# A change to a kernel

A Trainium2 kernel in raw Bass. Each change is traced through the code before it is run; then its result is given, and at the end why.

## The inputs

From the reference program:

~~~python
D_MODEL = 1024
BATCH = 1
SEQ = 256
DEPTH = 1
N_MIXERS = 2
ATT_HEADS = 8
ATT_HEAD_DIM = D_MODEL // ATT_HEADS
MOBA_BLOCK = 256
MOBA_TOPK = 3
MOBA_QUERY_CHUNK = 32
MLSTM_HEADS = 8
MLSTM_DV = D_MODEL // MLSTM_HEADS
MLSTM_DQK = MLSTM_DV // 2
MLSTM_CHUNK = 64
GATE_SOFTCAP = 15.0
D_FF = 4 * D_MODEL
RMS_EPS = 1e-6
N_ATTN_LAYERS = (DEPTH + N_MIXERS - 1) // N_MIXERS
N_MLSTM_LAYERS = DEPTH // N_MIXERS
DEPTH_2 = 2
CHUNK = 64
Q_BLOCK = 128
HEAD_DIM = 64
CONV_WIDTH = D_MODEL // 2
LRU_WIDTH = D_MODEL // 2
CONV_GROUPS = CONV_WIDTH // HEAD_DIM
LRU_HEADS = LRU_WIDTH // HEAD_DIM
SHORT_CONV_K = 3
LRU_CONV_K = 4
RG_C = 8.0
SB_HEADS = D_MODEL // HEAD_DIM
D_FF_2 = ((8 * D_MODEL // 3 + 255) // 256) * 256
N_MOD = 6
EPS = 1e-6
_drawn_inputs = setup_inputs
def setup_inputs(seed=0):
    out = dict(first_inputs(seed))
    for name, value in second_inputs(seed + 1).items():
        if name != "x":
            out[name + "_2"] = value
    return out
def setup_inputs(seed=0):
    import zlib
    import numpy as np
    out = dict(_drawn_inputs(seed))
    spreads = {}
    factors = {'l0_ada_b_2': 2.716,
     'l0_mix_norm_2': 8.0,
     'l0_conv_b_b_2': 64.0,
     'l0_rg_a_w_2': 3.487,
     'l0_rg_a_b_2': 64.0,
     'l0_rg_x_b_2': 64.0,
     'l0_ffn_norm_2': 64.0,
     'l1_ada_b_2': 4.141,
     'l1_mix_norm_2': 64.0,
     'l1_q_norm_2': 64.0,
     'l1_k_norm_2': 64.0,
     'l1_ffn_norm_2': 64.0,
     'l1_w_qkv_2': 2.669,
     'l1_w_out_2': 2.672}
    for name, (base, spread) in spreads.items():
        noise = np.random.default_rng([zlib.crc32(name.encode()), seed]).standard_normal(out[name].shape)
        drawn = base * np.exp(spread * noise) if base else spread * noise
        out[name] = __import__('jax').numpy.asarray(drawn.astype(out[name].dtype))
    for name, factor in factors.items():
        out[name] = (out[name] * factor).astype(out[name].dtype)
    return out
~~~

## The kernel

This version passes the check below. Parts that the changes do not touch are left out, as marked.

~~~python
from contextlib import ExitStack
import concourse.bass as bass
from concourse import mybir
F32 = mybir.dt.float32
F32R = mybir.dt.float32r
ALU = mybir.AluOpType
ACT = mybir.ActivationFunctionType
AX = mybir.AxisListType
P = 128
TOK = 256
NT = TOK // P
D = 1024
KB = D // P
CH = 512
# ... lines 15 to 66 left out
def block_program(nc, a, out):
    ctx = ExitStack()
    with ctx:
# ... lines 70 to 73 left out
        def sem(name):
            return ctx.enter_context(nc.semaphore(name))
# ... lines 76 to 87 left out
        gain = sb("gain", [P, 4, D])
# ... lines 89 to 91 left out
        ones = sb("ones", [P, P])
# ... lines 93 to 98 left out
        sums = sb("sums", [P, 2])
# ... lines 100 to 130 left out
        stick_keep, stick_left, stick_new = (gain[:, n, 0:2 * SC] for n in range(3))
# ... lines 132 to 135 left out
        xr = lru_buf(ada_raw[:, 2, 1024:2048])
        gate_r = lru_buf(scratch[:, 7168:8192])
        gate_i = lru_buf(scratch[:, 8192:9216])
        lru_b = lru_buf(scratch[:, 9216:10240])
        lru_a = lru_buf(xn_flat[:, 0:1024])
        lru_h = lru_buf(xn_flat[:, 1024:2048])
        hbuf = scratch[:, 0:1024].rearrange("p (b n) -> p b n", n=TOK)
        gbuf = scratch[:, 1024:2048].rearrange("p (b n) -> p b n", n=TOK)
        squares = scratch[:, 0:2048].rearrange("p (t n) -> p t n", t=NT)
        htok = scratch[:, 0:1024].rearrange("p (t n) -> p t n", t=NT)
        gtok = scratch[:, 1024:2048].rearrange("p (t n) -> p t n", t=NT)
        sg_h, sg_gate, sg_silu, sg_up = (scratch[:, n * CH:(n + 1) * CH].rearrange("p (b n) -> p b n", n=TOK)
                                         for n in range(4))
        acc = ps("acc", [P, 4, CH])
        ub = ps("ub", [P, 2, CH])
        tp = ps("tp", [P, 2, CH])
        o_bank = [acc[:, b, :] for b in range(4)] + [ub[:, 0, :], ub[:, 1, :], tp[:, 0, :], tp[:, 1, :]]
        def acc_tile(t):
            return acc[:, 2 * t:2 * t + 2, :].rearrange("p b n -> p (b n)")
        def hT_blocks(j):
            return slice(2 * (j % 2), 2 * (j % 2) + 2)
        last_h = aT_hi[:, 0:4, :], aT_lo[:, 0:4, :]
        def chunk_banks(ct):
            c = ct - T0["qkv2"]
            return tp[:, :, :] if c < 0 else acc[:, 2 * (c % 2):2 * (c % 2) + 2, :]
        def pair_out(p):
            bank = acc[:, p // 2, :] if p < 4 else ub[:, p // 2 - 2, :]
            return bank[:, (p % 2) * TOK:(p % 2 + 1) * TOK]
        def out_pairs(n):
            b = slice(2 * n, 2 * n + 2)
            if n < 2:
                return acc[:, n, :].rearrange("p (b n) -> p b n", n=TOK), hT_hi[:, b, :], hT_lo[:, b, :]
            return ub[:, n - 2, :].rearrange("p (b n) -> p b n", n=TOK), aT_hi[:, b, :], aT_lo[:, b, :]
        def sum_bank(m):
            if m in (18, 19):
                return acc[:, 2 + m % 2, :]
            if m < 8:
                return (tp[:, 1, :] if m < 4 else acc[:, 1, :], ub[:, 0, :], ub[:, 1, :], acc[:, 2, :])[m % 4]
            return (tp if m < 12 else ub)[:, m % 2, :]
        def flat(h):
            return h.rearrange("p b n -> p (b n)")
        apart = {2 * u + 1: tuple(flat(part) for part in pair) for u, pair in (
            (U_WO1 + 2, (hT_hi[:, :, :], hT_lo[:, :, :])),
            (U_WIN - 2, (aT_hi[:, 4:KB, :], aT_lo[:, 4:KB, :])),
            (U_WOUT0 + 2, (aT_hi[:, 4:KB, :], aT_lo[:, 4:KB, :])),
            (U_QKV2 - 1, (aT_hi[:, 4:KB, :], aT_lo[:, 4:KB, :])),
            (U_WOUT1 + 2, (aT_hi[:, 0:4, :], aT_lo[:, 0:4, :])))}
        before_in_slot = {v + SLOTS: v - SLOTS for v in apart}
        before_in_slot.update({2 * U_QKV2 + 1: 2 * U_QKV2 - 5, 2 * U_QKV2 + 3: 2 * U_QKV2 - 3})
        def slot_of(v):
            return (v + 2 * (v % 2) * (v > 2 * U_QKV2)) % SLOTS
        def rounded_part(v):
            return apart[v][0] if v in apart else w_hi[:, slot_of(v), :]
        def rest_part(v):
            return apart[v][1] if v in apart else w_lo[:, slot_of(v), :]
        hT_sums = flat(hT_hi[:, :, :]), flat(hT_lo[:, :, :])
        def ada_of(j, t):
            return 3 * (j % 2) + t
        def blocks_in(banks):
            return banks.rearrange("p a (b n) -> p a b n", n=TOK)
        def blocks_of(banks):
            return banks.rearrange("p a (b n) -> p b a n", n=TOK)
        NORMS_T = 3, 5
        def norm_banks(k, t):
            if k in NORMS_T:
                return [acc[:, 2 * t, :], acc[:, 2 * t + 1, :]]
            if k == 1:
                return [acc[:, 0, :], acc[:, 1, :]]
            if k == 2:
                return [tp[:, 0, :], tp[:, 1, :]]
            return [ub[:, 0, :], ub[:, 1, :]] if t else [tp[:, 0, :], tp[:, 1, :]]
# ... lines 207 to 212 stand in the diff
        hi_done = sem("hi_done")
        lo_done = sem("lo_done")
        w_used = sem("w_used")
        half_done = sem("half_done")
        tile0_first = sem("tile0_first")
        tile0_done = sem("tile0_done")
        tile1_gated = sem("tile1_gated")
        mix_loaded = [sem(f"mix_loaded{n}") for n in range(6)]
        mix_used = sem("mix_used")
        ada_loaded = [sem(f"ada_loaded{n}") for n in range(6)]
        ada_bias = sem("ada_bias")
        ada_used = sem("ada_used")
        ada_sum = sem("ada_sum")
        ada_out = sem("ada_out")
        ada_hi = sem("ada_hi")
        ada_lo = sem("ada_lo")
        ada_gain_done = sem("ada_gain_done")
        consts = sem("consts")
        pool_chain = sem("pool_chain")
        dve_chain = sem("dve_chain")
        act_chain = sem("act_chain")
        cols_T = sem("cols_T")
        cols_done = sem("cols_done")
        lam_exp = sem("lam_exp")
        lam_done = sem("lam_done")
        sq_done = sem("sq_done")
        sq_half = sem("sq_half")
        var_done = sem("var_done")
        x_half = sem("x_half")
        norm_scaled = sem("norm_scaled")
        rstd_done = sem("rstd_done")
        xn_done = sem("xn_done")
        nT_done = sem("nT_done")
        n_hi = sem("n_hi")
        n_lo = sem("n_lo")
        x_ready = sem("x_ready")
        chunk_a = sem("chunk_a")
        chunk_v = sem("chunk_v")
        cT0 = sem("cT0")
        cT1 = sem("cT1")
        cT_a = sem("cT_a")
        cT_v = sem("cT_v")
        v_a = sem("v_a")
        v_v = sem("v_v")
        qk_sq_done = sem("qk_sq_done")
        qk_ss_done = sem("qk_ss_done")
        qk_rstd_done = sem("qk_rstd_done")
        s_ready = sem("s_ready")
        s_max = sem("s_max")
        s_exp = sem("s_exp")
        s_norm = sem("s_norm")
        pT_ready = sem("pT_ready")
        pT_copied = sem("pT_copied")
        o_ready = sem("o_ready")
        o_hi = sem("o_hi")
        o_lo = sem("o_lo")
        new_sticks = sem("new_sticks")
        z_ready = sem("z_ready")
        z_masked = sem("z_masked")
        z_keep = sem("z_keep")
        z_beta = sem("z_beta")
        z_left = sem("z_left")
        z_w = sem("z_w")
        wT_ready = sem("wT_ready")
        wT_copied = sem("wT_copied")
        so_ready = sem("so_ready")
        so_hi = sem("so_hi")
        so_lo = sem("so_lo")
        act_h = sem("act_h")
        h_ready = sem("h_ready")
        g_rest = sem("g_rest")
# ... lines 284 to 319 left out
        gains = [a["norm_mix_pre"][0], a["norm_mix_post"][0], a["norm_ffn_pre"][0], a["norm_ffn_post"][0],
# ... lines 321 to 332 left out
        def _(sp):
# ... lines 334 to 369 left out
            def load_gain(n):
                sp.dma_start(gain[:, n % 4, :], gains[n].partition_broadcast(P)).then_inc(gain_loaded[n], 16)
# ... lines 372 to 393 left out
            for g, name in enumerate(("l0_rg_a_w_2", "l0_rg_x_w_2")):
                for e in range(2):
                    q = slice(LRU_HEAD * e, LRU_HEAD * (e + 1))
# ... lines 397 to 475 left out
            parts = [(t, slice(c * CH, (c + 1) * CH)) for t in range(NT) for c in range(2)]
# ... lines 477 to 481 left out
        def _(pool):
# ... lines 483 to 487 left out
            def start_sums(layer, third, dst=None):
                c = slice(third * UNIT, (third + 1) * UNIT)
# ... lines 490 to 507 left out
            pool.memset(ones[:, :], 1.0).then_inc(consts, 1)
# ... lines 509 to 550 left out
        def _(act):
# ... lines 552 to 555 left out
                act.wait_ge(act_chain, n_chain[0])
            def split_hi(u, i=None, per=0):
                if u >= U_END:
                    return
                for v in range(2 * u, 2 * u + 2):
                    split_part(v, i, per)
            def split_part(v, i=None, per=0):
                act.wait_ge(w_loaded[v % SLOTS], plus(16 * (v // SLOTS + 1), i, 16 * 2 * per // SLOTS))
                if v in before_in_slot:
                    act.wait_ge(w_used, before_in_slot[v] + 1)
                elif v >= SLOTS:
                    act.wait_ge(w_used, plus(v - SLOTS + 1, i, 2 * per))
                act.activation(rounded_part(v), w_raw[:, v % SLOTS, :], ACT.Copy).then_inc(hi_done, 1)
            def splits(u0, u1):
                for u in range(u0, u1):
                    split_hi(u)
            n_sq = [0]
            def row_square(t, src):
                n_sq[0] += 1
                act.activation(squares[:, t, :], src, ACT.Square, accum_out=sums[:, t:t + 1]).then_inc(sq_done, 1)
            def half_rstd(t, h, first):
                n_sq[0] += 1
                act.wait_ge(sq_done, n_sq[0])
                act.wait_ge(var_done, first)
                chained(act.activation(log_var[:, t:t + 1], half_sums[:, 2 * t + h:2 * t + h + 1], ACT.Ln,
                                       bias=var[:, t:t + 1]))
                act.activation(rstd[:, t:t + 1], log_var[:, t:t + 1], ACT.Exp, scale=-0.5).then_inc(rstd_done, 1)
            def half_square(t, h, src, done):
                act.activation(squares[:, t, h * CH:(h + 1) * CH], src, ACT.Square, scale=D ** -0.5,
                               accum_out=half_sums[:, 2 * t + h:2 * t + h + 1]).then_inc(done, 1)
            n_norm = [0]
            def norm(u, layer=None, parts=(0, 0, 0, 0)):
                k = n_norm[0]
                n_norm[0] += 1
                ada_parts(layer, parts[0], parts[1])
                for t in range(NT):
                    act.wait_ge(x_ready, 2 * (k - 1) + t + 1)
                    row_square(t, x[:, t, :])
                    if k == 4 or t == 1:
                        split_part(2 * u + 2 + t)
                    ada_parts(layer, parts[1 + t], parts[2 + t])
                    if t == 0:
                        norm_hi(k, 0)
                    if t == 0 and k in (3, 5):
                        split_part(2 * u + 2)
                norm_hi(k, 1)
            def norm_hi(k, t, groups=(0, 1)):
                for g in groups:
                    act.wait_ge(nT_done, 4 * k + 2 * t + g + 1)
                    act.activation(aT_hi[:, 4 * g:4 * g + 4, t * P:(t + 1) * P],
                                   norm_banks(k, t)[g].rearrange("p (b n) -> p b n", n=P), ACT.Copy).then_inc(n_hi, 1)
            def ada_parts(layer, n0, n1):
                for n in range(n0, n1):
                    c = ADA_ORDER[layer][n]
                    if layer and c == 10:
                        act.wait_ge(x_ready, 8)
                    act.wait_ge(ada_sum, 12 * layer + n + 1)
                    dst = mod[:, c * CH:(c + 1) * CH] if c < 10 else gate_ffn[:, (c - 10) * CH:(c - 9) * CH]
                    act.activation(dst, sum_bank(12 * layer + n), ACT.Copy).then_inc(ada_out, 1)
            def copy_chunk(u, bank, ct):
                act.wait_ge(w_used, parts_to(u + 2))
                if ct >= 2:
                    act.wait_ge(cT1, ct - 1)
                act.activation(tokbuf[:, ct % 2, 0, :], bank, ACT.Copy).then_inc(chunk_a, 1)
            def copy_features(u, bank, dst, b):
                act.wait_ge(w_used, parts_to(u + 2))
                act.activation(dst[:, b:b + 3:2, :], bank.rearrange("p (b n) -> p b n", n=TOK), ACT.Copy).then_inc(cT_a, 1)
            def copy_T(dst, ct, b, scale=1.0):
                act.wait_ge(cT0, ct + 1)
                act.activation(dst[:, b:b + 2, :], chunk_banks(ct)[:, 0, :].rearrange("p (b n) -> p b n", n=TOK),
                               ACT.Copy, scale=scale).then_inc(cT_a, 1)
# ... lines 627 to 633 stand in the diff
                act.wait_ge(consts, 1)
                for t in range(NT):
                    act.wait_ge(x_loaded[t], 16)
                    row_square(t, x[:, t, :])
                    act.wait_ge(sq_done, n_sq[0])
                    chained(act.activation(log_var[:, t:t + 1], sums[:, t:t + 1], ACT.Ln, scale=1.0 / D, bias=eps[:, 0:1]))
# ... lines 640 to 647 stand in the diff
                split_part(2 * u + 3)
            first_norm(U_QKV1)
            act.activation(ones_r[:, :], ones[:, :], ACT.Copy)
            def rounded(dst, src):
                act.activation(dst[0], src, ACT.Copy).then_inc(ada_hi, 1)
            for step, n in ATT_STEPS:
                if step == "H":
                    split_hi(U_QKV1 + n)
                elif step == "X":
                    act.wait_ge(cols_T, 1)
                    act.activation(cols[:, :, 0:N_ROWS], ub[:, 0, 0:64].rearrange("p (b r) -> p b r", r=16)[:, :, 0:N_ROWS],
                                   ACT.Copy).then_inc(cols_done, 1)
                    act.activation(silu_c[:, :], ub[:, 0, 64:64 + KB], ACT.Silu).then_inc(cols_done, 1)
                    act.wait_ge(cols_done, 1)
                    chained(act.activation(lam[:, 0, :], cols[:, :, R_LAMBDA], ACT.Abs))
                    act.preload_act_table_set("natural_log_exp_and_others")
                    act.activation(lam[:, 1, :], lam[:, 0, :], ACT.Exp, scale=-1.0).then_inc(lam_exp, 1)
                elif step == "E" and n == 0:
                    copy_chunk(U_QKV1, acc[:, 0, :], T0["qkv1"])
                elif step == "E" and n < 4:
                    copy_features(U_QKV1 + 2 * n, acc[:, 2 * (n % 2), :], qkT, 4 * QKV_CHUNKS[n])
                elif step == "E":
                    copy_v(U_QKV1 + 2 * n, n - 4)
                elif step == "T":
                    copy_T(qkT, T0["qkv1"], 4 * QKV_CHUNKS[n])
                elif step == "A":
                    act.wait_ge(s_max, n + 1)
                    r = n % 4
                    for t, lo, w in ((0, 0, P), (1, P, TOK)):
                        act.activation(prob[:, r, lo:lo + w], prob[:, r, lo:lo + w], ACT.Exp, scale=DH ** -0.5,
                                       bias=att_nmax[:, r, t:t + 1], accum_out=att_sum[:, r, t:t + 1]).then_inc(s_exp, 1)
                elif step == "W":
                    act.wait_ge(pT_ready, n + 1)
                    act.activation(probT[:, n, :], tp[:, n % 2, 0:SC], ACT.Copy).then_inc(pT_copied, 1)
                elif step == "V":
                    act.wait_ge(o_ready, n + 1)
                    act.activation(aT_hi[:, n, :], o_bank[n][:, 0:TOK], ACT.Copy).then_inc(o_hi, 1)
            def mlp_norm(u):
                n_norm[0] += 1
                act.wait_ge(tile0_first, 1)
                half_square(0, 0, acc[:, 0, :], sq_half)
                act.wait_ge(tile0_done, 1)
                half_square(0, 1, acc[:, 1, :], sq_done)
                half_rstd(0, 1, 1)
                act.wait_ge(w_used, parts_to(u - 1))
                half_square(1, 0, acc[:, 2, :], sq_half)
                act.wait_ge(x_half, 1)
                half_square(0, 0, x[:, 0, 0:CH], sq_half)
                act.wait_ge(x_ready, 1)
                half_square(0, 1, x[:, 0, CH:D], sq_done)
                half_rstd(0, 1, 3)
                act.wait_ge(post_scaled, 2)
                half_square(1, 1, acc[:, 3, :], sq_done)
                half_rstd(1, 1, 2)
                norm_hi(1, 0)
                split_part(2 * u + 2)
                split_part(2 * u + 3)
                act.wait_ge(x_half, 2)
                half_square(1, 0, x[:, 1, 0:CH], sq_half)
                act.wait_ge(x_ready, 2)
                half_square(1, 1, x[:, 1, CH:D], sq_done)
                half_rstd(1, 1, 4)
                ada_parts(0, 0, 2)
                norm_hi(1, 1)
            mlp_norm(U_MLP)
            def mlp_first(u):
                ada_parts(0, 2, 4)
                split_hi(u + 2)
                act.wait_ge(w_used, parts_to(u + 2))
                act.activation(gtok, tp[:, :, :], ACT.Relu).then_inc(act_h, 1)
                split_hi(u + 3)
                act.wait_ge(h_T, 1)
# ... lines 720 to 752 left out
            def win_norm(u):
# ... lines 754 to 769 left out
                norm_hi(2, 0)
# ... lines 771 to 778 left out
                norm_hi(2, 1)
# ... lines 780 to 936 left out
        def _(dve):
# ... lines 938 to 947 left out
            def split_part(v, i=None, per=0):
                dve.wait_ge(hi_done, hi_count(v, i, per))
                dve.tensor_tensor(rest_part(v), w_raw[:, v % SLOTS, :], rounded_part(v).bitcast(F32),
                                  ALU.subtract).then_inc(lo_done, 1)
# ... lines 952 to 959 left out
            def norm_rows(t, g, shift, out=0):
# ... lines 961 to 963 left out
                for g in range(2):
                    if out:
                        dve.wait_ge(ada_out, out + g + 1)
                    c = slice(g * CH, (g + 1) * CH)
                    dve.scalar_tensor_tensor(xn[:, t, c], src[:, c], rstd[:, t:t + 1], by[:, c], ALU.mult,
                                             op).then_inc(xn_done, 1)
            def norm_lo(t, q):
# ... lines 971 to 973 left out
                part = (slice(None), slice(4 * q, 4 * q + 4), slice(t * P, (t + 1) * P))
                bank_lo(aT_lo[part], aT_hi[part], norm_banks(k, t)[q].rearrange("p (b n) -> p b n", n=P)).then_inc(n_lo, 1)
            half = slice(0, CH), slice(CH, D)
# ... lines 977 to 1045 left out
            def columns(n):
                return slice(0, D) if n is None else slice(n * CH, (n + 1) * CH)
# ... lines 1048 to 1090 left out
                dve.wait_ge(tile0_first, n // 2 + 1)
                gated(0, g_mod, 0)
                if out:
                    split_part(2 * u_end + 1)
                dve.wait_ge(tile0_done, n + 1)
                gated(0, g_mod, 1).then_inc(x_ready, 1)
                dve.wait_ge(x_ready, 2 * n + 1)
                norm_scale(0, g)
                dve.wait_ge(w_used, parts_to(u_end - 1))
                gated(1, g_mod, 0)
                norm_rows(0, g, shift, out)
                if not out:
                    split_part(2 * u_end + 1)
                dve.wait_ge(w_used, parts_to(u_end))
                gated(1, g_mod, 1).then_inc(x_ready, 1)
                norm_lo(0, 0)
                if out:
                    norm_lo(0, 1)
                dve.wait_ge(x_ready, 2 * n + 2)
                if out:
                    norm_scale(1, g)
                else:
                    dve.tensor_tensor(xn[:, 1, 0:CH], x[:, 1, 0:CH], g[:, 0:CH], ALU.mult).then_inc(norm_scaled, 1)
                    norm_lo(0, 1)
                    dve.tensor_tensor(xn[:, 1, CH:D], x[:, 1, CH:D], g[:, CH:D], ALU.mult).then_inc(norm_scaled, 1)
                    dve.wait_ge(norm_scaled, 4)
                norm_rows(1, g, shift)
                split_part(2 * u_end + 2)
                norm_lo(1, 0)
                split_part(2 * u_end + 3)
                norm_lo(1, 1)
            def ada(slot, loads, third, col, before, i=None, per=0, step=0, src=None, dst=None):
                dve.wait_ge(ada_loaded[slot], plus(16 * loads, i, 16 * step))
                if before:
                    dve.wait_ge(ada_used, plus(before, i, per))
                part = mod[:, third * UNIT:(third + 1) * UNIT] if dst is None else dst
                dve.scalar_tensor_tensor(part, ada_slot[slot] if src is None else src, silu_c[:, bass.ds(col, 1)], part,
                                         ALU.mult, ALU.add).then_inc(ada_used, 1)
            def ada_mix(n):
                if n == 0:
                    dve.wait_ge(cols_done, 2)
                    dve.wait_ge(ada_bias, 16 * 3)
                dve.wait_ge(mix_loaded[n % 6], 16 * (n // 6 + 1))
                if n >= 2:
                    dve.wait_ge(mix_used, n - 1)
                part = mod[:, n % 2 * D:(n % 2 + 1) * D]
                dve.scalar_tensor_tensor(part, mix_slot[n % 6], silu_c[:, n // 2:n // 2 + 1], part,
                                         ALU.mult, ALU.add).then_inc(mix_used, 1)
            n_rests = [0]
            def rounded_rest(dst, src):
                n_rests[0] += 1
                dve.wait_ge(ada_hi, n_rests[0])
                dve.tensor_tensor(dst[1], src, dst[0].bitcast(F32), ALU.subtract).then_inc(ada_lo, 1)
            def ada_gain(layer, c, out):
                dve.wait_ge(ada_out, out)
                g = 4 + 2 * layer + (c == 4)
                dve.wait_ge(gain_loaded[g], 16)
                part = mod[:, c * D:(c + 1) * D]
                dve.scalar_tensor_tensor(part, part, 1.0, gain[:, g % 4, :], ALU.add, ALU.mult).then_inc(ada_gain_done, 1)
            def copy_chunk(u, bank, ct):
                dve.wait_ge(w_used, parts_to(u + 2))
                if ct >= 2:
                    dve.wait_ge(cT1, ct - 1)
                dve.tensor_copy(tokbuf[:, ct % 2, 1, :], bank).then_inc(chunk_v, 1)
            def copy_features(u, bank, dst, b):
                dve.wait_ge(w_used, parts_to(u + 2))
                dve.tensor_copy(dst[:, b + 1:b + 4:2, :], bank.rearrange("p (b n) -> p b n", n=TOK)).then_inc(cT_v, 1)
            def copy_T(dst, ct, b, scale=1.0):
                dve.wait_ge(cT1, ct + 1)
                dve.tensor_scalar(dst[:, b + 2:b + 4, :], chunk_banks(ct)[:, 1, :].rearrange("p (b n) -> p b n", n=TOK),
                                  scale, None, ALU.mult).then_inc(cT_v, 1)
# ... lines 1162 to 1167 stand in the diff
                for c in range(2):
                    dve.wait_ge(gain_spread, c + 1)
                    dve.scalar_tensor_tensor(xn[:, t, c * CH:(c + 1) * CH], x[:, t, c * CH:(c + 1) * CH], rstd[:, t:t + 1],
                                             acc[:, 2 + c, :], ALU.mult, ALU.mult).then_inc(xn_done, 1)
                if t == 0:
                    split_part(2 * U_QKV1)
                    norm_lo(0, 0)
                    split_part(2 * U_QKV1 + 1)
            norm_lo(0, 1)
            norm_lo(1, 0)
            norm_lo(1, 1)
            def lambda_columns():
                dve.wait_ge(lam_exp, 1)
                e, s, s2, q, m = (lam[:, n, :] for n in (1, 3, 4, 5, 6))
                chained(dve.tensor_scalar(lam[:, 2, :], e, 2.0, None, ALU.add))
                chained(dve.reciprocal(lam[:, 2, :], lam[:, 2, :]))
                chained(dve.tensor_tensor(s, e, lam[:, 2, :], ALU.mult))
                chained(dve.tensor_tensor(s2, s, s, ALU.mult))
                chained(dve.tensor_scalar(q, s2, 1.0 / 19.0, None, ALU.mult))
                for n in range(8, 0, -1):
                    chained(dve.scalar_tensor_tensor(q, q, 1.0 / (2 * n + 1), s2, ALU.add, ALU.mult))
                chained(dve.scalar_tensor_tensor(q, q, 1.0, s, ALU.add, ALU.mult))
                chained(dve.tensor_scalar(m, cols[:, :, R_LAMBDA], -1.0, 0.0, ALU.mult, ALU.max))
                chained(dve.scalar_tensor_tensor(q, q, 2.0, m, ALU.mult, ALU.add))
                chained(dve.tensor_scalar(lam[:, 8, :], q, RG_C, None, ALU.mult))
                dve.tensor_scalar(lam[:, 9, :], q, -RG_C, None, ALU.mult).then_inc(lam_done, 1)
            def att_max_of(h):
                r = h % 4
                dve.wait_ge(s_ready, h + 1)
                if h >= 4:
                    dve.wait_ge(pT_ready, h - 3)
                slope = 2.0 ** (-8.0 * (h + 1) / HEADS)
                chained(dve.scalar_tensor_tensor(prob[:, r, :], neg_dist[:, :], slope * DH ** 0.5, ub[:, h % 2, 0:SC],
                                                 ALU.mult, ALU.add))
                dve.reduce_max(att_max[:, r, 0:1], prob[:, r, 0:P], AX.X)
                chained(dve.reduce_max(att_max[:, r, 1:2], prob[:, r, P:SC], AX.X))
                dve.tensor_scalar(att_nmax[:, r, :], att_max[:, r, :], -DH ** -0.5, None, ALU.mult).then_inc(s_max, 1)
            def att_norm(h):
                r = h % 4
                dve.wait_ge(s_exp, 2 * h + 2)
                chained(dve.reciprocal(att_rsum[:, r, :], att_sum[:, r, :]))
                for t, lo, n in ((0, 0, P), (1, P, TOK)):
                    dve.tensor_scalar(prob[:, r, lo:lo + n], prob[:, r, lo:lo + n], att_rsum[:, r, t:t + 1], None,
                                      ALU.mult).then_inc(s_norm, 1)
            for step, n in ATT_STEPS:
                if step == "L":
                    split_lo(U_QKV1 + n)
                elif step == "J":
                    split_part(2 * U_QKV1 + n)
                elif step == "Y":
                    lambda_columns()
                elif step == "E" and n == 0:
                    copy_chunk(U_QKV1, acc[:, 1, :], T0["qkv1"])
                elif step == "E" and n < 4:
                    copy_features(U_QKV1 + 2 * n, acc[:, 2 * (n % 2) + 1, :], qkT, 4 * QKV_CHUNKS[n])
                elif step == "E":
                    copy_v(U_QKV1 + 2 * n, n - 4)
                elif step == "T":
                    copy_T(qkT, T0["qkv1"], 4 * QKV_CHUNKS[n])
                elif step == "S":
                    if n == 0:
                        dve.wait_ge(consts, 5)
                    att_max_of(n)
                elif step == "A":
                    att_norm(n)
                elif step == "G":
                    ada_mix(n)
                elif step == "V":
                    dve.wait_ge(o_hi, n + 1)
                    bank_lo(aT_lo[:, n, :], aT_hi[:, n, :], o_bank[n][:, 0:TOK]).then_inc(o_lo, 1)
            dve.wait_ge(gain_loaded[1], 16)
            dve.wait_ge(gain_loaded[2], 16)
            dve.wait_ge(mix_used, 16)
            mlp_norm(U_MLP, gain[:, 1, :], gain[:, 2, :])
            def ada_third(j, t, i=None):
                before = 3 * j - 2 + t if j > 1 else max(2 * j + t - 1, 0)
# ... lines 1244 to 1304 left out
            dve.wait_ge(gain_loaded[3], 16)
            dve.wait_ge(ada_gain_done, 1)
            win_norm(U_WIN, gain[:, 3, :], G_M, SH_M)
# ... lines 1308 to 1494 left out
        def _(pe):
            def part_ready(v, i=None, per=0):
                pe.wait_ge(lo_done, plus(v + 1, i, 2 * per))
            def project_tile(v, t, k, outp, op_hi, op_lo, start, stop):
                wh, wl, q = rounded_part(v), rest_part(v), slice(t * P, (t + 1) * P)
                for n in range(2):
                    c = slice(n * CH, (n + 1) * CH)
# ... lines 1502 to 1505 left out
            def project(u, h, bank, i=None, per=0, first=0, operand=None, lo_count=0, parts=(0, 1)):
                op_hi, op_lo = operand or (aT_hi[:, 4 * h:4 * h + 4, :], aT_lo[:, 4 * h:4 * h + 4, :])
                if lo_count:
                    for q in range(2):
                        part_ready(2 * u + q, i, per)
                        for t in range(NT):
                            for k in range(2 * q, 2 * q + 2):
                                c = slice((k % 2) * CH, (k % 2 + 1) * CH)
# ... lines 1514 to 1517 left out
                    for q in range(2):
                        for t in range(NT):
                            for k in range(2 * q, 2 * q + 2):
                                c = slice((k % 2) * CH, (k % 2 + 1) * CH)
# ... lines 1522 to 1531 left out
            def down_block(v, k, t, n, start, stop, lo=True, operand=(hT_hi, hT_lo)):
                wh, wl, q, c = rounded_part(v), rest_part(v), slice(t * P, (t + 1) * P), slice(n * CH, (n + 1) * CH)
# ... lines 1534 to 1600 left out
            def project_T(u, h, banks, i=None, per=0):
                for q in range(2):
                    v = 2 * u + q
                    part_ready(v, i, per)
                    for f in range(2):
                        outp = banks[f][:, h * TOK:(h + 1) * TOK]
                        for k in range(4):
                            c, b = slice(k * HALF + f * P, k * HALF + (f + 1) * P), 4 * q + k
# ... lines 1609 to 1613 left out
            def project_T_wide(u, banks, i=None, per=0):
                for q in range(2):
                    v = 2 * u + q
                    part_ready(v, i, per)
                    for k in range(4):
                        b = 4 * q + k
                        c = [slice(k * HALF + f * P, k * HALF + (f + 1) * P) for f in range(2)]
# ... lines 1621 to 1719 left out
                    products(t, 2, aT_hi, rest_part)
                pe.wait_ge(n_lo, 4)
                products(1, 2, aT_lo, rounded_part).then_inc(w_used, 1)
                pe.wait_ge(hi_done, hi_count(2 * u + 3))
                for t in range(NT):
                    products(t, 3, aT_hi, rounded_part)
                    products(t, 3, aT_lo, rounded_part)
                part_ready(2 * u + 3)
                for t in range(NT):
                    last = products(t, 3, aT_hi, rest_part, end=True)
                last.then_inc(w_used, 1)
            def no_sums():
                return None
            def hidden_T(h, out):
                n = h.shape[-1] // P
                for b in range(n):
                    for t in range(NT):
                        q = (b % 2) * TOK + t * P
                        last = pe.transpose(out[:, b // 2, q:q + P], h[:, t, b * P:(b + 1) * P], ident[:, :])
                last.then_inc(h_T, 1)
            def out_unit(u, order, n, operand=None, lo_count=0, parts=(0, 1)):
                c, h = order[n]
                project(u + n, h, lambda t: acc[:, 2 * t + c, :], first=order[0][1], operand=operand,
                        lo_count=lo_count, parts=parts)
            def out_last(u, order, lo_count=0, sums=()):
                v, h = 2 * u + 4, order[2][1]
                op_hi, op_lo = aT_hi[:, 4 * h:4 * h + 4, :], aT_lo[:, 4 * h:4 * h + 4, :]
                def tile(t, p):
                    return project_tile(v + p, t, 2 * (p % 2), acc[:, 2 * t + p // 2, :], op_hi, op_lo, False, p % 2 == 1)
                if lo_count:
                    for p, t in ((0, 0), (0, 1), (1, 0)):
                        part_ready(v + p)
                        for n in range(2):
                            for w in (rounded_part(v + p), rest_part(v + p)):
                                pe.matmul(acc[:, 2 * t, :], op_hi[:, 2 * p + n, t * P:(t + 1) * P],
                                          w[:, n * CH:(n + 1) * CH], start=False, stop=False)
                    pe.wait_ge(y_lo, lo_count)
                    for p, t in ((0, 0), (0, 1), (1, 0)):
                        for n in range(2):
                            last = pe.matmul(acc[:, 2 * t, :], op_lo[:, 2 * p + n, t * P:(t + 1) * P],
                                             rounded_part(v + p)[:, n * CH:(n + 1) * CH], start=False,
                                             stop=p == 1 and n == 1)
                        if t == 1:
                            last.then_inc(w_used, 1)
                    last.then_inc(tile0_first, 1)
                else:
                    part_ready(v)
                    tile(0, 0)
                    tile(1, 0).then_inc(w_used, 1)
                    part_ready(v + 1)
                    tile(0, 1).then_inc(tile0_first, 1)
                for p in (2, 3):
                    part_ready(v + p)
                    last = tile(0, p)
                last.then_inc(tile0_done, 1)
                if sums:
                    ada_sums(1, *sums)
                for p in (1, 2, 3):
                    tile(1, p).then_inc(w_used, 1)
            def chunk_T(ct, before):
                if before:
                    pe.wait_ge(cT_a, before)
                    pe.wait_ge(cT_v, before)
                par = ct % 2
                for g, done in enumerate((cT0, cT1)):
                    for b in range(2):
                        for t in range(NT):
                            last = pe.transpose(chunk_banks(ct)[:, g, b * TOK + t * P:b * TOK + (t + 1) * P],
                                                tokbuf[:, par, t, (2 * g + b) * P:(2 * g + b + 1) * P], ident[:, :])
                    last.then_inc(done, 1)
            pe.wait_ge(consts, 1)
# ... lines 1791 to 1802 stand in the diff
                pe.matmul(ub[:, h % 2, 0:P], q[:, 0:P], k[:, 0:P], start=True, stop=True)
                return pe.matmul(ub[:, h % 2, P:SC], q[:, P:TOK], k[:, :], start=True, stop=True)
            def weights_T(h, w):
                for n in range(3):
                    last = pe.transpose(tp[:, h % 2, n * P:(n + 1) * P], w[:, n * P:(n + 1) * P], ident[:, :])
                return last
            def weighted(o, wT, v0, v1):
                pe.matmul(o[:, 0:P], v0, wT[:, 0:P], start=True, stop=True)
                pe.matmul(o[:, P:TOK], v0, wT[:, P:2 * P], start=True, stop=False)
                return pe.matmul(o[:, P:TOK], v1, wT[:, 2 * P:SC], start=False, stop=True)
            weights = chunks = 0
            for step, n in ATT_STEPS:
                if step == "U" and 1 < n < 12:
                    c = n // 2
                    if c >= 2 and n % 2 == 0:
                        pe.wait_ge(cT_a, C0["qkv1"] + c - 1)
                        pe.wait_ge(cT_v, C0["qkv1"] + c - 1)
                    if 1 <= c < 4:
                        project_T(U_QKV1 + n, n % 2, [acc[:, 2 * (c % 2) + p, :] for p in range(2)])
                    else:
                        project(U_QKV1 + n, n % 2, lambda t: acc[:, 2 * (c % 2) + t, :])
                elif step == "U" and n >= 12:
                    pe.wait_ge(o_lo, 8 if n >= 14 else 4)
                    if n < 14:
                        out_unit(U_WO1, OUT_LO_FIRST, n - 12)
                    elif n == 14:
                        out_last(U_WO1, OUT_LO_FIRST)
                elif step == "X":
                    pe.wait_ge(rows_loaded, 16 * 7)
                    for b in range(LB):
                        pe.transpose(ub[:, 0, 16 * b:16 * b + N_ROWS], rows[:, b * P:(b + 1) * P], ident[0:N_ROWS, 0:N_ROWS])
                    pe.transpose(ub[:, 0, 64:64 + KB], c_rows[:, :], ident[0:KB, 0:KB]).then_inc(cols_T, 1)
                elif step == "T":
                    pe.wait_ge(chunk_a, T0["qkv1"] + 1)
                    pe.wait_ge(chunk_v, T0["qkv1"] + 1)
                    chunk_T(T0["qkv1"], C0["qkv1"])
                    chunks = n + 1
                elif step == "S":
                    if n == 0:
                        pe.wait_ge(cols_done, 2)
                    pe.wait_ge(cT_a, C0["qkv1"] + (4 if n >= HEADS // 2 else 2))
                    pe.wait_ge(cT_v, C0["qkv1"] + (4 if n >= HEADS // 2 else 2))
                    if n >= 2:
                        pe.wait_ge(s_max, n - 1)
                    scores(n, qkT[:, n, :], qkT[:, HEADS + n, :]).then_inc(s_ready, 1)
                elif step == "W":
                    pe.wait_ge(s_norm, 2 * n + 2)
                    pe.wait_ge(cT_a, C0["qkv1"] + chunks)
                    pe.wait_ge(cT_v, C0["qkv1"] + chunks)
                    if n >= 2:
                        pe.wait_ge(pT_copied, n - 1)
                    weights_T(n, prob[:, n % 4, :]).then_inc(pT_ready, 1)
                    weights = n + 1
                elif step == "V":
                    pe.wait_ge(v_a, 2)
                    pe.wait_ge(v_v, 2)
                    pe.wait_ge(pT_copied, HEADS if n >= 6 else n + 1)
                    if n >= 4:
                        pe.wait_ge(s_max, HEADS)
                    f = slice(n * DH, (n + 1) * DH)
                    weighted(o_bank[n][:, 0:TOK], probT[:, n, :], vtok[:, 0, f], vtok[:, 1, f]).then_inc(o_ready, 1)
            ub_banks = ub[:, 0, :], ub[:, 1, :]
            tp_banks = tp[:, 0, :], tp[:, 1, :]
            def rounded_sums(m, halves, n, of=(0, 1)):
                pe.wait_ge(ada_lo, n)
                for i in of:
                    hi, lo = (part[i] for part in halves)
                    out = sum_bank(m + i) if len(hi.shape) == 2 else blocks_of_bank(sum_bank(m + i), hi.shape[-1])
                    pe.matmul(out, ones_r[:, :], hi, start=True, stop=False)
                    pe.matmul(out, ones_r[:, :], lo, start=False, stop=True).then_inc(ada_sum, 1)
            def blocks_of_bank(bank, n):
# ... lines 1874 to 1876 left out
            def ada_sums(layer, n0, n1):
                for n in range(n0, n1):
# ... lines 1879 to 1882 left out
                    pe.matmul(sum_bank(m), ones[:, :], of[:, c * CH:(c + 1) * CH], start=True,
# ... lines 1884 to 1999 left out
            def pair_scores(p):
                for q, k, lo in ((slice(0, P), slice(0, P), 0), (slice(P, TOK), slice(0, TOK), P)):
                    for e in range(2):
                        f = slice(SB_DH * e, SB_DH * (e + 1))
                        last = pe.matmul(ub[:, e, lo:lo + k.stop], qkT[f, p, q], qkT[f, KB + p, k], start=True, stop=True)
                return last
            def pair_weighted(p):
                out = pair_out(p)
                for v, q, w in ((0, slice(0, TOK), slice(0, TOK)), (1, slice(P, TOK), slice(TOK, SC))):
                    for e in range(2):
                        f = slice(SB_DH * e, SB_DH * (e + 1))
# ... lines 2011 to 2013 left out
            for step, n in STICK_STEPS:
# ... lines 2015 to 2041 left out
                elif step == "W":
# ... lines 2043 to 2045 left out
                    for e in range(2):
                        for b in range(3):
                            q = slice(e * SC + b * P, e * SC + (b + 1) * P)
# ... lines 2049 to 2079 left out
~~~

## The check

Each version is built for the chip and then run in the instruction-level simulator with its race detector on. The run must end, and the outputs must be finite and agree with the reference within bounds. A version can fail by a data race, a semaphore race, a deadlock, NaN or inf, wrong values, a read of memory that it has not written, or a refusal by the build. The simulator fills memory that was never written with NaN and refuses most reads of bytes that still belong to an earlier tile.

## Change 1, to the kernel above

~~~diff
--- before.py
+++ after.py
@@ -207,6 +207,7 @@
         x_loaded = [sem("x_loaded0"), sem("x_loaded1")]
         rows_loaded = sem("rows_loaded")
         small_loaded = sem("small_loaded")
+        gain_cleared = sem("gain_cleared")
         gain_spread = sem("gain_spread")
         gain_loaded = [sem(f"gain_loaded{n}") for n in range(8)]
         w_loaded = [sem(f"w_loaded{n}") for n in range(SLOTS)]
@@ -627,7 +628,8 @@
             def copy_v(u, n):
                 act.wait_ge(w_used, parts_to(u + 2))
                 act.activation(vtok[:, 0, n * CH:(n + 1) * CH], acc[:, 2 * n, :], ACT.Copy).then_inc(v_a, 1)
-            act.dma_start(gain[0:P:P // 2, 0, 0:CH], gains[0].rearrange("(a n) -> a n", a=2)).then_inc(gain_loaded[0], 16)
+            act.wait_ge(gain_cleared, 1)
+            act.dma_start(gain[0:1, 0, :], gains[0].rearrange("(a n) -> a n", a=1)).then_inc(gain_loaded[0], 16)
             def first_norm(u):
                 n_norm[0] += 1
                 act.preload_act_table_set("natural_log_exp_and_others")
@@ -640,8 +642,8 @@
                     act.activation(rstd[:, t:t + 1], log_var[:, t:t + 1], ACT.Exp, scale=-0.5).then_inc(rstd_done, 1)
                     if t == 0:
                         split_part(2 * u)
+                        split_part(2 * u + 1)
                         norm_hi(0, 0, (0,))
-                        split_part(2 * u + 1)
                 norm_hi(0, 0, (1,))
                 split_part(2 * u + 2)
                 norm_hi(0, 1)
@@ -1162,6 +1164,7 @@
             def copy_v(u, n):
                 dve.wait_ge(w_used, parts_to(u + 2))
                 dve.tensor_copy(vtok[:, 1, n * CH:(n + 1) * CH], acc[:, 2 * n + 1, :]).then_inc(v_v, 1)
+            dve.memset(gain[:, 0, :], 0.0).then_inc(gain_cleared, 1)
             for t in range(NT):
                 n_rstd[0] += 1
                 dve.wait_ge(rstd_done, n_rstd[0])
@@ -1791,12 +1794,11 @@
             def warm_up(n):
                 for _ in range(n):
                     pe.matmul(ub[:, 0, :], ones[:, :], ones[:, :].unsqueeze(1).broadcast_to([P, 4, P]), start=True, stop=True)
-            warm_up(3)
+            warm_up(2)
             pe.wait_ge(gain_loaded[0], 16)
             for n in range(2):
-                q = slice(n * P // 2, n * P // 2 + 1)
-                pe.matmul(acc[:, 2 + n, :], ones[q, :], gain[q, 0, 0:CH], start=True, stop=True).then_inc(gain_spread, 1)
-            warm_up(1)
+                pe.matmul(acc[:, 2 + n, :], ones[:, :], gain[:, 0, n * CH:(n + 1) * CH], start=True,
+                          stop=True).then_inc(gain_spread, 1)
             pe.wait_ge(consts, 2)
             first_entry(U_QKV1, (acc[:, 0, :], acc[:, 1, :]))
             def scores(h, q, k):
~~~

### Trace

1. Hunks in order.
 - A new semaphore `gain_cleared`.
 - ACT: a wait on `gain_cleared`, then the gain DMA writes `gain[0:1, 0, :]` (1 partition x 1024) in place of partitions 0 and 64 x 512.
 - ACT `first_norm`: `split_part(2 * u + 1)` moves ahead of `norm_hi(0, 0, (0,))`.
 - DVE: a new memset of `gain[:, 0, :]` that increments `gain_cleared`.
 - PE: `warm_up(3)` becomes 2 and the later `warm_up(1)` goes. The two spread matmuls take all 128 partitions of `ones` and of `gain[:, 0, n * CH:(n + 1) * CH]`, into `acc[:, 2 + n, :]`, still incrementing `gain_spread`.

2. Semaphore `gain_cleared`: one increment, by DVE; one wait, at 1, by ACT. Nothing printed clears it, so no other increment can meet that wait. The Trainium skill gives 256 semaphores on the core, of which some are reserved. The printed declarations stay below that, though SLOTS is not printed.

3. DMA shape. `gains[0]` is a row of D = 1024, as `gain[:, n % 4, :]` in `load_gain` confirms for its siblings. The rearrange with a=1 gives [1, 1024]; the destination `gain[0:1, 0, :]` is [1, 1024] too. The old form was 2 x 512, the same 1024 values. It steps no partitions in a later dim and stays inside the row. The semaphore still gains 16, and PE waits for the full 16, the value at which the DMA page says all data has landed.

4. Can the memset overwrite the loaded row? DVE runs `dve.memset(gain[:, 0, :], 0.0).then_inc(gain_cleared, 1)`; ACT runs `act.wait_ge(gain_cleared, 1)` and only then the `dma_start`. The increment is attached to the memset itself, so it comes at completion, and the wait stands on the issuing sequencer. The order is memset, DMA, `gain_loaded[0]` = 16, PE. PE does not wait on `gain_cleared` directly, but its wait on `gain_loaded[0]` implies it, because that DMA is issued only after the clear. Partitions 1 to 127 are therefore ordered as well as partition 0.

5. Can the new ACT wait form a cycle? The memset stands before the `for t in range(NT)` loop, thus before `dve.wait_ge(rstd_done, ...)` and `gain_spread`. The printed DVE text before it is function definitions and small lists; lines 938-947, 977-1045 and 1048-1090 are left out. Nothing printed makes the memset depend on ACT or PE. ACT then proceeds to `consts`, written by Pool, and to `x_loaded`. No cycle among the printed lines.

6. Values of the spread. `lhsT` = `ones[:, :]` is [128, 128], the moving operand [128, 512] in fp32, one 2 KiB bank out. Every output row m is the sum over k of 1.0 * gain[k, col] = gain[0, col] + 127 zeros. For n = 0 the columns are 0:512 into acc bank 2; for n = 1, 512:1024 into bank 3. DVE reads `acc[:, 2 + c, :]` against `x[:, t, c * CH:(c + 1) * CH]`, so the halves match. `ones` is fully written under `pe.wait_ge(consts, 1)`. Without the memset partitions 1 to 127 would be NaN; with it every byte of the operand has a writer.

7. Counts and banks. `gain_spread` goes 1, 2, and DVE waits for c + 1 = 1, 2, unchanged. Bank 2 is read by DVE while PE may write bank 3: different banks, no collision. Both matmuls have start=True, so stale bits do not matter.

8. Warm-ups. They write `ub[:, 0, :]` from `ones` alone, carry no increment, and no printed line reads their result. The removed one carries no wait with it; `pe.wait_ge(consts, 2)` remains.

9. Moved split. Old ACT order: split 2u, n_hi 1, split 2u+1, n_hi 2. New: split 2u, split 2u+1, n_hi 1, n_hi 2. The k-th `hi_done` still belongs to the same part, and the k-th `n_hi` to the same group. DVE runs xn tile 0, split 2u, `norm_lo(0, 0)`, split 2u+1; its earlier waits only see `hi_done` higher. Could the moved split wait for something after norm_hi? `split_part` waits on `w_loaded`, and on `w_used` only from v >= SLOTS; the first unit's part should lie below that, though the constant is unseen. Its weight load needs no norm in any printed line. Its writer slot differs from that of part 2u, so no new reuse arises.

10. Later use of gain slot 0: `gains[4]` and `stick_keep` overwrite it. The guarding lines of sp are left out. An order after the PE reads also covers the memset and the DMA, through step 4's chain.

11. Weighing: the riskiest new access is the PE read of partitions 1 to 127, closed by `act.wait_ge(gain_cleared, 1)` ahead of the DMA that PE awaits. No fault stands in the printed lines; the forecast is a pass.

Verdict before the run: it passes the check (chance of passing: 93 in 100).

### Result

The version passed the check. It also gave the right result on a Trainium2 chip.

## Why change 1 passed

A near version failed with a data race:

~~~text
PsumBankConflict: PSUM bank conflict (core 0): PE WRITE(acc) and the earlier PE WRITE(acc) both use PSUM bank 2, partitions 0-31, and nothing orders them: the earlier instruction is PE instruction #4 and engine PE is only synchronized with PE instructions through #0. PSUM collision: two Tensor Engine matmuls from different row tiles (stationary operands at SBUF partitions 0 and 32, tiling mode 32x128) write the same PSUM bank quadrant (partitions 0-127 and 0-127) without ordering. The PE array runs different row tiles of one tiling mode concurrently; on trn2 this is NRT error 1004 (PSUM_COLLISION) at 4 or more fp32 columns per matmul and silently wrong sums at 1-2 columns.
[cut]
~~~

From that version to this one (the hunks that bear on the fault; 2 others are left out):

~~~diff
--- before.py
+++ after.py
@@ -628,5 +629,6 @@
                 act.wait_ge(w_used, parts_to(u + 2))
                 act.activation(vtok[:, 0, n * CH:(n + 1) * CH], acc[:, 2 * n, :], ACT.Copy).then_inc(v_a, 1)
-            act.dma_start(gain[0:P:P // 4, 0, 0:TOK], gains[0].rearrange("(a n) -> a n", a=4)).then_inc(gain_loaded[0], 16)
+            act.wait_ge(gain_cleared, 1)
+            act.dma_start(gain[0:1, 0, :], gains[0].rearrange("(a n) -> a n", a=1)).then_inc(gain_loaded[0], 16)
             def first_norm(u):
                 n_norm[0] += 1
@@ -1162,9 +1165,10 @@
                 dve.wait_ge(w_used, parts_to(u + 2))
                 dve.tensor_copy(vtok[:, 1, n * CH:(n + 1) * CH], acc[:, 2 * n + 1, :]).then_inc(v_v, 1)
+            dve.memset(gain[:, 0, :], 0.0).then_inc(gain_cleared, 1)
             for t in range(NT):
                 n_rstd[0] += 1
                 dve.wait_ge(rstd_done, n_rstd[0])
                 for c in range(2):
-                    dve.wait_ge(gain_spread, 4)
+                    dve.wait_ge(gain_spread, c + 1)
                     dve.scalar_tensor_tensor(xn[:, t, c * CH:(c + 1) * CH], x[:, t, c * CH:(c + 1) * CH], rstd[:, t:t + 1],
                                              acc[:, 2 + c, :], ALU.mult, ALU.mult).then_inc(xn_done, 1)
@@ -1791,11 +1795,9 @@
                 for _ in range(n):
                     pe.matmul(ub[:, 0, :], ones[:, :], ones[:, :].unsqueeze(1).broadcast_to([P, 4, P]), start=True, stop=True)
-            warm_up(3)
+            warm_up(2)
             pe.wait_ge(gain_loaded[0], 16)
-            for n in (0, 2, 1, 3):
-                q = slice(n * P // 4, n * P // 4 + 1)
-                pe.matmul(acc[:, 2 + n // 2, n % 2 * TOK:(n % 2 + 1) * TOK], ones[q, :], gain[q, 0, 0:TOK], start=True,
-                          stop=True, tile_position=(n * P // 4, 0)).then_inc(gain_spread, 1)
-            warm_up(1)
+            for n in range(2):
+                pe.matmul(acc[:, 2 + n, :], ones[:, :], gain[:, 0, n * CH:(n + 1) * CH], start=True,
+                          stop=True).then_inc(gain_spread, 1)
             pe.wait_ge(consts, 2)
             first_entry(U_QKV1, (acc[:, 0, :], acc[:, 1, :]))
~~~

The easiest place to break was the broadcast of the first gain row through PE. The rule comes from the PSUM page and the message: two TensorE writes from different row tiles of one tiling mode into one bank and quadrant need an order, and issue order on PE gives none.

The near version used `q = slice(n * P // 4, n * P // 4 + 1)` with `tile_position=(n * P // 4, 0)`. For n = 0 and n = 1 the operands start at partitions 0 and 32, and `2 + n // 2` sends both to `acc[:, 2, :]`, in different column halves. That is the pair the message describes, with no wait between them; n = 2 and n = 3 would repeat it in `acc[:, 3, :]` (not run).

Here `ones[:, :], gain[:, 0, n * CH:(n + 1) * CH]` spans all 128 partitions, so the spread uses no separate row tiles, and each bank gets one matmul. The price is 127 operand partitions that must be zero: `dve.memset(gain[:, 0, :], 0.0)` writes them, and `act.wait_ge(gain_cleared, 1)` puts the row's DMA after it. The kernel before the change used row tiles at partitions 0 and 64, but with `acc[:, 2 + n, :]` their banks differed, which protected it.

The trace in hindsight. Steps 4 and 6 decided it: memset, then DMA, then PE, with each output the gain value plus 127 zeros. Step 7 treated only DVE against PE in different banks; the trace never asked whether two PE row tiles meet in one bank, though step 6's full-height operands and one bank per matmul answer it.

Steps 5 and 10 rested on left-out lines, and step 9 on the unprinted SLOTS and first unit number. The pass settles, for the simulator, that neither the new wait nor the moved split stops the run and that the reuse of gain slot 0 is ordered. The correct chip result is a separate run.

To carry over. When a broadcast matmul's operands are cut to a few partitions, check that different row tiles of one tiling mode never write one PSUM bank and quadrant unordered; when it is widened to all partitions instead, check that every added partition is zeroed before the load that the matmul waits for.
